# A change to a kernel

A Trainium2 kernel in raw Bass. Each change is traced through the code before it is run; then its result is given, and at the end why.

## The inputs

From the reference program:

~~~python
D_MODEL = 1024
BATCH = 1
SEQ = 256
DEPTH = 2
HEAD_DIM = 64
ROT_DIM = HEAD_DIM // 4
ROPE_THETA = 500000.0
A_HEADS = D_MODEL // HEAD_DIM
A_KV_HEADS = 4
A_GROUP = A_HEADS // A_KV_HEADS
CMP_BLOCK = 32
CMP_STRIDE = 16
CMP_HID = 256
SLC_BLOCK = 64
N_SEL = 16
NSA_WIN = 512
Q_BLOCK = 128
A_Q = A_HEADS * HEAD_DIM
A_KV = A_KV_HEADS * HEAD_DIM
A_SPLITS = tuple(A_Q + i * A_KV for i in range(7))
A_IN = A_Q + 6 * A_KV + 3 * A_HEADS
B_HEADS = D_MODEL // HEAD_DIM
B_KV_HEADS = 2
B_GROUP = B_HEADS // B_KV_HEADS
SWA_WIN = 128
SWA_BLOCK = 128
B_Q = B_HEADS * HEAD_DIM
B_KV = B_KV_HEADS * HEAD_DIM
D_FF = 2816
N_EXPERTS = 8
TOP_K = 2
D_FF_EXPERT = 3584
MOE_BLOCK = 128
N_A_LAYERS = DEPTH // 2
N_B_LAYERS = DEPTH - N_A_LAYERS
N_DENSE = (DEPTH + 1) // 2
N_MOE = DEPTH // 2
ALPHA = (2 * DEPTH) ** 0.25
BETA = (8 * DEPTH) ** -0.25
LN_EPS = 1e-5
NEG = -1e30
FORCE = 1e9
kernel_name = "yoco_nsa_swa_sink_moe_deepnorm"
_drawn_inputs = setup_inputs
def setup_inputs(seed: int = 0) -> dict:
    key = jax.random.key(seed)
    ks = jax.random.split(key, 20)
    f32 = jnp.float32
    nrm = lambda k, shape, s: jax.random.normal(k, shape, f32) * s
    return {
        "x": nrm(ks[0], (BATCH, SEQ, D_MODEL), 1.0),
        "positions": jnp.arange(SEQ, dtype=jnp.int32)[None, :] + jax.random.randint(ks[1], (BATCH, 1), 0, 4096, dtype=jnp.int32),
        "w_in_a": nrm(ks[2], (N_A_LAYERS, D_MODEL, A_IN), D_MODEL ** -0.5),
        "w_out_a": nrm(ks[3], (N_A_LAYERS, A_Q, D_MODEL), BETA * A_Q ** -0.5),
        "cmp_pos": nrm(ks[4], (N_A_LAYERS, 2, CMP_BLOCK, HEAD_DIM), 0.1),
        "cmp_w1": nrm(ks[5], (N_A_LAYERS, 2, CMP_BLOCK * HEAD_DIM, CMP_HID), (CMP_BLOCK * HEAD_DIM) ** -0.5),
        "cmp_w2": nrm(ks[6], (N_A_LAYERS, 2, CMP_HID, HEAD_DIM), CMP_HID ** -0.5),
        "w_kv_shared": nrm(ks[7], (D_MODEL, 2 * B_KV), D_MODEL ** -0.5),
        "w_q_b": nrm(ks[8], (N_B_LAYERS, D_MODEL, B_Q), D_MODEL ** -0.5),
        "w_out_b": nrm(ks[9], (N_B_LAYERS, B_Q, D_MODEL), BETA * B_Q ** -0.5),
        "sinks_b": nrm(ks[10], (N_B_LAYERS, B_HEADS), 0.5),
        "ln_g": 1.0 + nrm(ks[11], (DEPTH, 2, D_MODEL), 0.02),
        "ln_b": nrm(ks[12], (DEPTH, 2, D_MODEL), 0.02),
        "dense_w_in": nrm(ks[13], (N_DENSE, D_MODEL, 2 * D_FF), D_MODEL ** -0.5),
        "dense_w_out": nrm(ks[14], (N_DENSE, D_FF, D_MODEL), BETA * D_FF ** -0.5),
        "moe_router": nrm(ks[15], (N_MOE, D_MODEL, N_EXPERTS), D_MODEL ** -0.5),
        "moe_w_in": nrm(ks[16], (N_MOE, N_EXPERTS, D_MODEL, 2 * D_FF_EXPERT), D_MODEL ** -0.5),
        "moe_w_out": nrm(ks[17], (N_MOE, N_EXPERTS, D_FF_EXPERT, D_MODEL), BETA * D_FF_EXPERT ** -0.5),
    }
def setup_inputs(seed=0):
    import zlib
    import numpy as np
    out = dict(_drawn_inputs(seed))
    spreads = {}
    factors = {'cmp_pos': 3.519, 'sinks_b': 8.0}
    for name, (base, spread) in spreads.items():
        noise = np.random.default_rng([zlib.crc32(name.encode()), seed]).standard_normal(out[name].shape)
        drawn = base * np.exp(spread * noise) if base else spread * noise
        out[name] = __import__('jax').numpy.asarray(drawn.astype(out[name].dtype))
    for name, factor in factors.items():
        out[name] = (out[name] * factor).astype(out[name].dtype)
    return out
~~~

## The kernel

This version passes the check below. Parts that the changes do not touch are left out, as marked.

~~~python
from contextlib import ExitStack
import concourse.bass as bass
from concourse import mybir
from concourse.bass import ds
F32 = mybir.dt.float32
F32R = mybir.dt.float32r
BF16 = mybir.dt.bfloat16
I32 = mybir.dt.int32
ALU = mybir.AluOpType
ACT = mybir.ActivationFunctionType
X = mybir.AxisListType.X
P = 128
SEQ, D, HD = 256, 1024, 64
NT = SEQ // P
DC = D // P
# ... lines 16 to 21 left out
FF, FFE, NE = 2816, 3584, 8
# ... lines 23 to 27 left out
UNIT = 2048
# ... lines 29 to 60 left out
EXPERT = [(kind, half, c) for half in range(2) for kind in "gu" for c in range(DC)]
# ... lines 62 to 71 left out
LAST_G = [EXPERT.index(("g", half, DC - 1)) for half in range(2)]
LAST_U = [EXPERT.index(("u", half, DC - 1)) for half in range(2)]
ROWS_AT, FIRST_ROWS_AT = 20, 30
PUT_AT = LAST_U[0]
def attention_jobs(order, nbr):
    jobs = []
    for pb, tiles in enumerate(order):
        left = {tt: [(b, h0) for h0 in range(0, 4, 512 // (nbr * P * (tt + 1))) for b in range(2)] for tt in range(NT)}
        size = {tt: len(left[tt]) for tt in range(NT)}
        for t in tiles:
            if t in "xy":
                jobs.append(("cmp", 0, 0, "xy".index(t), 0, 16, 32, False, False))
                continue
# ... lines 85 to 89 left out
JOBS_A = attention_jobs(("11001111x00y11", "001100111111"), 2)
# ... lines 91 to 102 left out
STAGED_A, LATE_A = (4, 6), (6, 8)
# ... lines 104 to 111 left out
N_DENSE = FF // 256
TURNS = {"cmpkv": 2, "slckv": 1, "winkv": 1, "gate": 1, "q0": 2, "q1": 2, "kv": 1, "qb0": 1, "qb1": 1}
def decoder_kernel(nc, x, positions, w_in_a, w_out_a, cmp_pos, cmp_w1, cmp_w2, w_kv_shared, w_q_b, w_out_b,
                   sinks_b, ln_g, ln_b, dense_w_in, dense_w_out, moe_router, moe_w_in, moe_w_out, out):
    ctx = ExitStack()
    with ctx:
        def sb(name, shape, dt=F32):
            return ctx.enter_context(nc.sbuf_tensor(name, shape, dt))
        def sem(name):
            return ctx.enter_context(nc.semaphore(name))
# ... lines 122 to 125 left out
        earlier = sb("earlier", [P, P], BF16)
# ... lines 127 to 143 left out
        router = sb("router", [P, DC, NE])
        router32 = sb("router32", [P, DC, 32])
# ... lines 146 to 194 left out
        hTh, slot9 = place(("hTh", [P, DC, SEQ], F32R), ("slot9", [P, UNIT], F32))
        hTl = place(("hTl", [P, DC, SEQ], F32R))
        hTf = slot9[:, :].rearrange("p (c n) -> p c n", c=DC)
        arena, arena_r = place(("arena", [P, 12800], F32), ("arena_r", [P, 12800], F32R))
        def room(at, *shape, of=None):
# ... lines 200 to 202 left out
            v = (arena if of is None else of)[:, at:at + n]
# ... lines 204 to 224 left out
        actTh = room(0, FF // P, SEQ, of=arena_r)
        actTl = room(5632, FF // P, SEQ, of=arena_r)
        silu = room(11264, 2, 512)
        xgT = room(0, DC, CAP)
        xg = room(768, GROUPS, 256)
        act = room(1536, GROUPS, BLOCK)
        actT = room(2880, 2, GROUPS, CHUNKS, 32)
        ysb = room(5568, GROUPS, 256)
        pick = room(6336, NT, CAP)
        put = room(6528, NT, GROUPS, P)
        putT = room(7296, GROUPS, NT, P)
        hp = room(2880, NT, DC, P)
        parts = room(4928, NT, P)
# ... lines 238 to 244 stand in the diff
        first_landed = sem("first_landed")
        posr_landed = sem("posr_landed")
        half_rounded = sem("half_rounded")
        half_split = sem("half_split")
        used = sem("used")
        x_landed = [sem(f"x_landed{tt}") for tt in range(NT)]
        pos_landed = sem("pos_landed")
        small_landed = sem("small_landed")
        ln_landed = sem("ln_landed")
        ident_ready = sem("ident_ready")
# ... lines 255 to 262 left out
        high = sem("high")
# ... lines 264 to 292 left out
        silu_ready = sem("silu_ready")
        act_ready = sem("act_ready")
# ... lines 295 to 342 left out
        e_in = moe_w_in[0].rearrange("e (p c) (m n) -> e p c m n", c=DC, n=HALF)
# ... lines 344 to 346 left out
        def start_item(sp, n):
# ... lines 348 to 350 left out
            if kind == "in_a":
                w = min(512, A_IN - 512 * c)
                depth = 4 if w == 512 else DC
# ... lines 354 to 364 left out
            elif kind == "dense_in":
                at = k * FF + 256 * c
                sp.dma_start(slot.rearrange("p (c n) -> p c n", c=DC), d_in[:, :, at:at + 256]).then_inc(sig, 32)
            elif kind == "dense_out":
                sp.dma_start(slot.rearrange("p (c n) -> p c n", c=2), d_out[:, 2 * k:2 * k + 2, :]).then_inc(sig, 32)
            elif kind == "kv":
                sp.dma_start(slot.rearrange("p (c n) -> p c n", c=DC), kv_w).then_inc(sig, 32)
# ... lines 372 to 375 left out
        def size_of(n):
            return DC * 48 if n < N_FIRST and ITEMS[n][:2] == ("in_a", 5) else UNIT
        BEFORE = [32 * sum(1 for n in range(N_FIRST) if n % RING == s) for s in range(RING)] + [0] * (SLOTS - RING)
        def out_bank(proj, j):
# ... lines 380 to 383 left out
            return (j - len(proj) + (2 if proj is PROJ_A else 0)) % 4
# ... lines 385 to 392 left out
        def expert_used(eng, i, k):
            eng.wait_ge(used, N_FIRST + k + 1 + PER_EXPERT * i)
        def moved(eng, n):
            if n >= 0:
                mine = [m for m in range(n + 1) if MOVER[m] == MOVER[n]]
                eng.wait_ge(moved_v if MOVER[n] == "v" else moved_a, len(mine))
# ... lines 399 to 402 left out
        T_JA = T_HID + 1
        def number_turns(start, jobs, late, each):
            of_jobs, of_late = [], []
            for i in range(len(jobs) + LAG):
                ahead = jobs is JOBS_B and i == AHEAD_B
# ... lines 408 to 417 left out
        job_a, late_a, T_H1 = number_turns(T_JA, JOBS_A, LATE_A, TURNS["q1"])
        first_a += late_a
        T_H2 = T_H1 + 4
# ... lines 421 to 433 left out
        for of_jobs, jobs in ((job_a, JOBS_A), (job_b, JOBS_B)):
            for i, job in enumerate(jobs):
                MOVER[of_jobs[i]] = "a" if job[0] == "main" and job[3] and i % 4 in ((0, 2) if jobs is JOBS_A else (0, 1, 2)) else "v"
# ... lines 437 to 439 left out
        for first, banks, movers in ((T_X, (4, 5, 6, 7), "vvvv"), (T_H1, (4, 5, 6, 7), "aavv"),
                                     (T_H2, (0, 1, 4, 6), "aavv"), (T_H3, (4, 5, 6, 7), "aavv")):
# ... lines 442 to 445 left out
        def _(sp):
# ... lines 447 to 464 left out
            for n in range(3, N_FIRST):
                if n >= RING and whole(n - RING):
                    sp.wait_ge(used, n - RING + 1)
# ... lines 468 to 470 left out
            def expert_item(i, k, expert, first=False):
# ... lines 472 to 474 left out
                if not first or before >= 0:
                    sp.wait_ge(used, N_FIRST + before + 1 + PER_EXPERT * i)
# ... lines 477 to 482 left out
                else:
                    sp.wait_ge(used, N_FIRST)
# ... lines 485 to 525 left out
        def _(pool):
# ... lines 527 to 595 left out
            pool.tensor_scalar(pre[:, :, :], h[:, :, :], ALPHA, None, ALU.mult).then_inc(e_added, 1)
# ... lines 597 to 615 left out
        def _(act_e):
# ... lines 617 to 621 left out
            def split_weights(upto):
                upto = min(upto, N_FIRST)
                for n in range(n_round[0], upto):
# ... lines 625 to 627 left out
                    if n >= SPLITS:
                        act_e.wait_ge(used, halves_last(n) + 1)
# ... lines 630 to 632 left out
            def turn_h(first, tt):
                for q in range(2):
                    n = 2 * tt + q
                    act_e.wait_ge(turned, first + n + 1)
                    act_e.activation(hTh[:, 4 * q:4 * q + 4, tt * P:tt * P + P],
                                     bank[TBANK[first + n]][:, :].rearrange("p (c n) -> p c n", c=4), ACT.Copy)\
                         .then_inc(high, 1)
# ... lines 640 to 655 left out
            def stage_part(j, proj, base, nturn, last):
                kind, _, tt, w = proj[j]
                if j == len(proj) - NT:
                    act_e.wait_ge(late_done, 1 if proj is PROJ_A else 2)
                else:
                    act_e.wait_ge(used, last[j // NT] + 1)
# ... lines 662 to 715 left out
            def projections(proj, base, first, last, upto):
                for m in range(upto):
# ... lines 718 to 723 left out
                    if m == 1 and proj is PROJ_A:
# ... lines 725 to 732 left out
            act_e.wait_ge(used, n_cmp + 1)
# ... lines 734 to 756 left out
            def attention(jobs, base, mbase, of_jobs, n_out, acc_base, swa, along):
# ... lines 758 to 767 left out
                for i in range(len(jobs) + LAG_V + 1):
# ... lines 769 to 798 left out
                    if i > LAG_V:
                        _, pb, _, tt, _, _, _, _, closes = jobs[i - LAG_V - 1]
                        if closes:
                            act_e.wait_ge(summed, mbase + mains(jobs, i - LAG_V))
                            act_e.activation(hTh[:, 4 * pb:4 * pb + 4, tt * P:tt * P + P],
# ... lines 804 to 809 left out
            def move_low(first, k):
                for q in range(2):
                    act_e.wait_ge(lowered, 2 * k + q + 1)
                    act_e.activation(hTl[:, 4 * q:4 * q + 4, 0:P],
                                     bank[TBANK[first + q]][:, :].rearrange("p (c n) -> p c n", c=4), ACT.Copy)\
                         .then_inc(moved_a, 1)
            def permute(tt):
                act_e.wait_ge(h_ready, 8 + 2 * tt + 2)
                act_e.activation(hp[:, tt, :, :], h[:, tt, :].rearrange("p (q c) -> p c q", c=DC), ACT.Copy).then_inc(permuted, 1)
# ... lines 819 to 843 left out
                    if k:
                        split_weights((AT["q_b"], N_FIRST)[k - 1] + 2)
                    turn_h(first, 1)
                    load_norm(k + 1)
            attention(JOBS_A, 0, 0, job_a, AT["out_a"], 0, False, along_a)
            split_weights(AT["out_a"] + 5)
            norm_part(0, T_H1)
            for c in range(N_DENSE + 1):
                if c < N_DENSE:
                    n = AT["dense_in"] + 2 * c
                    split_weights(n + 1 + SPLITS)
# ... lines 855 to 861 stand in the diff
                            for tt in range(NT):
                                preload(4 + 2 * half + tt, tt, half)
                    if c == 3:
                        act_e.wait_ge(zeros_ready, 1)
                        for half in range(2):
                            act_e.dma_start(xb.rearrange("(s p) n -> p s n", p=P)[:, :, 512 * half:512 * half + 512],
                                            zeros.rearrange("p (s n) -> p s n", s=1).to_broadcast([P, GROUPS * NE * CAP // P, 512]))\
                                 .then_inc(zero_filled, 16)
                if c >= 1:
                    act_e.wait_ge(act_ready, c)
                    act_e.activation(actTh[:, 2 * c - 2:2 * c, :],
                                     silu[:, (c - 1) % 2, :].rearrange("p (a n) -> p a n", a=2), ACT.Copy)\
                         .then_inc(act_high, 1)
            split_weights(AT["dense_out"] + N_DENSE + 1)
# ... lines 876 to 890 left out
            def gate_half(i, half):
# ... lines 892 to 896 left out
                for s in range(GROUPS):
                    act_e.activation(act[:, s, :], bank[s][:, 0:BLOCK], ACT.Silu).then_inc(e_silu, 1)
# ... lines 899 to 930 left out
        def _(pe):
# ... lines 932 to 938 left out
            def product(out_, lhs, rhs, start, stop):
                (lh, ll), (rh, rl) = lhs, rhs
                pe.matmul(out_, lh, rh, start=start, stop=False, skip_group_check=True)
                pe.matmul(out_, ll, rh, start=False, stop=False, skip_group_check=True)
                return pe.matmul(out_, lh, rl, start=False, stop=stop, skip_group_check=True)
            def both(n, depth, size=UNIT):
                return [part(n, tile, size).rearrange("p (c n) -> p c n", c=depth) for tile in (wh, wl)]
            def turn(n, sources):
                before = [m for m in range(n) if TBANK[m] == TBANK[n]]
                if before:
                    moved(pe, before[-1])
# ... lines 950 to 969 left out
            def project_part(m, proj, n, first_item, tt):
                w = proj[NT * m][3]
                depth = 4 if w == 512 else DC
                if n == 0:
                    pe.wait_ge(half_split, 1)
                    moved(pe, T_X + 2 * tt)
                else:
                    ready(n)
                if n == 1:
                    moved(pe, T_X + 3)
                wts = both(n, depth, DC * w if w < 256 else UNIT)
                for c in range(depth):
# ... lines 982 to 984 left out
                    lhs = [t[:, cc_, tt * P:tt * P + P] for t in (hTh, hTl)]
                    ins = product(bank[out_bank(proj, NT * m + tt)][:, 0:w], lhs, [t[:, c, :] for t in wts],
                                  cc_ == 0, cc_ == DC - 1)
                if tt == NT - 1:
                    ins.then_inc(used, 1)
                elif NT * m >= len(proj) - NT and n > first_item:
                    ins.then_inc(late_done, 1)
            def project_gates(n):
                ready(n)
                wts = both(n, DC, DC * 48)
                for c in range(DC):
                    ins = product(bank[0][0:48, 0:SEQ], [t[:, c, :] for t in wts], [t[:, c, :] for t in (hTh, hTl)],
                                  c == 0, c == DC - 1)
                ins.then_inc(used, 1)
# ... lines 999 to 1015 left out
            def bank_free(b, before):
                moved(pe, [n for n in range(before) if TBANK[n] == b][-1])
# ... lines 1018 to 1051 left out
            for k in range(2):
# ... lines 1053 to 1055 left out
                for j in range(8):
                    for kv in range(2):
# ... lines 1058 to 1060 left out
                        if j == 7:
                            ins.then_inc(used, 1)
# ... lines 1063 to 1067 left out
            def along_a(i):
# ... lines 1069 to 1074 left out
                if i == 2:
                    there = bank[TBANK[T_HID]]
                    moved(pe, T_HID)
# ... lines 1078 to 1095 left out
            def attention(jobs, base, mbase, of_jobs, acc_base, n_out, along, late, late_at, mix_at, first):
                for i in range(len(jobs) + LAG_V):
# ... lines 1098 to 1102 left out
                    if i < len(jobs) and jobs[i][0] == "cmp":
# ... lines 1104 to 1107 left out
                        moved(pe, late_a[tt])
                        moved(pe, late_a[tt] + 1)
                        mask = cmpmask[:, tt, :].rearrange("p (a n) -> p a n", a=1).to_broadcast([P, 16, 32])
                        pe.matmul(sc[:, :].rearrange("p (k n) -> p k n", k=16), identb[:, :], mask,
                                  start=True, stop=False, skip_group_check=True)
                        for r in range(8):
                            ins = pe.matmul(sc[:, 64 * r:64 * r + 64], qT[:, r, tt * P:tt * P + P],
                                            kcbd[:, r // 4, :, :].rearrange("p b n -> p (b n)"),
                                            start=False, stop=(r == 7), skip_group_check=True)
                        ins.then_inc(scored, 1)
                    elif i < len(jobs) and jobs[i][2] == 0:
                        _, pb, _, tt, h0, nh, w, opens, _ = jobs[i]
                        nbr = 512 // (nh * w)
                        if nbr == 1 and pb and opens:
                            moved(pe, late_b[tt])
# ... lines 1123 to 1128 left out
                        for b in range(2):
                            if i + b >= 4:
                                pe.wait_ge(expd, base + i + b - 3)
                            elif jobs is JOBS_A and i + b == 2:
                                pe.wait_ge(cmp_act, 1)
                            pe.matmul(score_bank(jobs, i + b)[:, :].rearrange("p (k n) -> p k n", k=nh * nbr)[:, :, w - wm:],
                                      identb[:, :], mask, start=True, stop=False, skip_group_check=True)
                        for k in range(nh):
                            for b in range(2):
                                half = slice(64 * b, 64 * b + 64)
                                keys = kT[half, pb, :, 0:w] if nbr == 2 else kT[half, 0, 0:1, 0:w]
                                ins = pe.matmul(score_bank(jobs, i + b)[:, k * nbr * w:(k + 1) * nbr * w]
                                                .rearrange("p (a n) -> p a n", a=nbr),
                                                qrT[half, 4 * pb + h0 + k, tt * P:tt * P + P], keys,
                                                start=False, stop=(k == nh - 1), skip_group_check=True)
# ... lines 1144 to 1146 left out
                    ahead = jobs is JOBS_B and i == AHEAD_B
                    if i in late_at and ahead:
                        late(late_at.index(i))
                    if LAG <= i < len(jobs) + LAG:
                        j = i - LAG
                        if by_pool(jobs[j]):
                            pe.wait_ge(normed, (0 if jobs is JOBS_A else pooled(JOBS_A, len(JOBS_A))) + pooled(jobs, j + 1))
                        else:
                            pe.wait_ge(normed_v, base - (0 if jobs is JOBS_A else pooled(JOBS_A, len(JOBS_A)))
# ... lines 1156 to 1159 left out
                    if i >= LAG_V and jobs[i - LAG_V][0] == "main" and jobs[i - LAG_V][2] == 1:
# ... lines 1161 to 1165 left out
                        moved(pe, of_jobs[j - 1])
                        moved(pe, of_jobs[j])
# ... lines 1168 to 1176 left out
                        for a, c in blocks:
                            for b in range(2):
                                ins = pe.matmul(acc[64 * b:64 * b + 64, h0 * P:(h0 + nh) * P].rearrange("p (k n) -> p k n", k=nh),
                                                vz[:, c, a, pb if nbr == 2 else 0, 64 * b:64 * b + 64], pair[b][:, a, c, :, :],
                                                start=(opens and (a, c) == blocks[0]),
                                                stop=(closes and nbr == 1 and (a, c) == blocks[-1]), skip_group_check=True)
                                if (a, c) == blocks[-1] and not (b and closes and nbr == 2):
                                    ins.then_inc(summed, 1)
                        if closes and nbr == 2:
                            moved(pe, of_jobs[[n for n, x in enumerate(jobs) if x[0] == "cmp"][tt]])
                            for r in range(4):
                                ins = pe.matmul(acc[:, r * P:r * P + P], vblk[:, pb, r % 2, :], pcT[tt][:, 2 * pb + r // 2, :],
                                                start=False, stop=(r == 3), skip_group_check=True)
                            ins.then_inc(summed, 1)
                    if jobs is JOBS_A and i in late_at:
                        turn_second(len(PROJ_A) - NT + late_at.index(i), first_a)
                mix_part(n_out, 0, 1, 1)
            def mix_part(n0, k, half, tt):
# ... lines 1195 to 1199 left out
                wts = both(n, 4)
                for r in range(4):
                    lhs = [t[:, 4 * k + r, tt * P:tt * P + P] for t in (hTh, hTl)]
                    ins = product(bank[2 * half + tt][:, :], lhs, [t[:, r, :] for t in wts],
                                  (half == 0 and k == 0 and r == 0), (k == 1 and r == 3))
                if tt == NT - 1:
                    ins.then_inc(used, 1)
# ... lines 1207 to 1213 left out
            def next_h(k, first, tt):
                for n in range(2 * tt, 2 * tt + 2):
# ... lines 1216 to 1218 left out
                    if before:
                        moved(pe, before[-1])
                    for c in range(4):
                        ins = pe.matmul(bank[TBANK[first + n]][:, c * P:c * P + P],
                                        h[:, tt, (4 * q + c) * P:(4 * q + c + 1) * P], ident[:, :], is_transpose=True,
                                        start=(c == 0), stop=(c == 3), skip_group_check=True)
                    ins.then_inc(turned, 1)
            def lower_h(k, first):
                pe.wait_ge(nident_ready, 1)
                for q in range(2):
                    pe.wait_ge(high, 4 * (k + 1) + q + 1)
                    pe.matmul(bank[TBANK[first + q]][:, :].rearrange("p (c n) -> p c n", c=4), nident[:, :],
                              hTh[:, 4 * q:4 * q + 4, 0:P], start=False, stop=True, skip_group_check=True)\
                      .then_inc(lowered, 1)
            def route(tt):
                pe.wait_ge(router_wide, 1)
                for c in range(DC):
# ... lines 1236 to 1242 left out
                    ins = pe.matmul(bank[0][32 * j:32 * j + 32, tt * P:tt * P + P], router32[:, c, :],
                                    hTf[:, c, tt * P:tt * P + P], start=(tt == 0 and c < 4), stop=(c >= 4),
                                    skip_group_check=True)
                ins.then_inc(tile_routed, 1)
            def add_parts():
                for tt in range(NT):
                    pe.wait_ge((parts_a, parts_v)[tt], 1)
                    ins = pe.matmul(bank[4][:, tt * NE:tt * NE + NE], parts[:, tt, :], quads[:, :], start=True, stop=True,
                                    skip_group_check=True)
                ins.then_inc(routed, 1)
            moved(pe, T_HID - 1)
            moved(pe, T_HID - 2)
            attention(JOBS_A, 0, 0, job_a, 0, AT["out_a"], along_a, late_a_turn, LATE_A, MIX_A, T_JA)
            mix_out(AT["out_a"], 4)
            next_h(0, T_H1, 0)
            keep_warm(7, 1)
            lower_h(0, T_H1)
            keep_warm(7, 7)
# ... lines 1261 to 1291 stand in the diff
                    [(c, tt) for tt in range(NT) for c in range(N_DENSE - 2, N_DENSE)]:
                n = AT["dense_out"] + c
                if tt == 0:
# ... lines 1295 to 1300 stand in the diff
                                      [t[:, 2 * c + j, tt * P:tt * P + P] for t in (actTh, actTl)],
                                      [t[:, j, 512 * half:512 * half + 512] for t in wts],
                                      False, (c == N_DENSE - 1 and j == 1))
                    if tt == NT - 1 and half == 1:
                        ins.then_inc(used, 1)
                    elif c == N_DENSE - 1:
                        ins.then_inc(mixed, 1)
            next_h(1, T_H2, 0)
            keep_warm(3, 1)
            lower_h(1, T_H2)
            out_banks_free(0, len(PROJ_A))
            moved(pe, T_H2)
# ... lines 1313 to 1315 left out
            moved(pe, T_H2 + 2)
            project_part(0, PROJ_B, FIRST_B[0], FIRST_B[0], 1)
            moved(pe, T_H2 + 1)
            project_part(0, PROJ_B, LAST_B[0], FIRST_B[0], 0)
            moved(pe, T_H2 + 3)
# ... lines 1321 to 1331 left out
            moved(pe, T_JB - 1)
            moved(pe, T_JB - 2)
# ... lines 1334 to 1351 left out
            def gather():
                pe.wait_ge(e_pick, 1)
                pe.wait_ge(permuted, NT)
                for c in range(DC):
                    for tt in range(NT):
                        ins = pe.matmul(bank[2 + c // 4][:, (c % 4) * CAP:(c % 4) * CAP + CAP], hp[:, tt, c, :],
                                        pick[:, tt, :], start=(tt == 0), stop=(tt == NT - 1), skip_group_check=True)
                    if c % 4 == 3:
                        ins.then_inc(e_gathered, 1)
            def turn_put():
# ... lines 1362 to 1366 left out
                for s in range(GROUPS):
                    for tt in range(NT):
                        ins = pe.matmul(bank[7][:, 256 + s:257 + s], put[:, tt, s, :], gate_col[:, tt, :],
                                        start=(tt == 0), stop=(tt == NT - 1), skip_group_check=True)
                ins.then_inc(e_putT, 1)
            def put_back():
                for tt in range(NT):
                    for s in range(GROUPS):
# ... lines 1375 to 1378 left out
                        for j in range(4):
# ... lines 1380 to 1382 left out
                            ins = pe.matmul(bank[4 * tt + j][:, 0:256], putT[rows, s, tt, :], ysb[rows, s, :], start=False,
                                            stop=(s == GROUPS - 1), skip_group_check=True)
                            if s == GROUPS - 1:
                                ins.then_inc(e_back, 1)
            def expert_step(i, last=False):
                pe.wait_ge(e_first, 1)
                pe.wait_ge(e_x, i + 1)
                for k, (kind, half, c) in enumerate(EXPERT):
# ... lines 1391 to 1402 left out
                    if kind == "o":
                        for m in range(2):
                            for s in range(GROUPS):
                                for j in range(4):
                                    ins = pe.matmul(bank[6 + s // 2][32 * j:32 * j + 32, 256 * (s % 2):256 * (s % 2) + 256],
                                                    actT[:, half, s, 2 * c + m, :], slot[:, 1024 * m + 256 * j:1024 * m + 256 * j + 256],
                                                    start=(half == 0 and c == 0 and m == 0 and s != 1),
                                                    stop=(half == 1 and c == CHUNKS // 2 - 1 and m == 1), skip_group_check=True)
                    else:
                        for s in range(GROUPS):
                            for j in range(4):
                                ins = pe.matmul(bank[s + GROUPS * (kind == "u")][32 * j:32 * j + 32, 0:BLOCK],
                                                xgT[:, c, 32 * s:32 * s + 32], slot[:, BLOCK * j:BLOCK * j + BLOCK],
                                                start=(c == 0), stop=(c == DC - 1), skip_group_check=True)
                    ins.then_inc(used, 1)
# ... lines 1418 to 1432 left out
        def _(dve):
# ... lines 1434 to 1439 left out
            def split_weights(upto):
                upto = min(upto, N_FIRST)
                for n in range(n_split[0], upto):
                    if whole(n):
                        continue
# ... lines 1445 to 1457 left out
            def turn_h(first):
                for n in range(4):
                    tt, q = n // 2, n % 2
                    n_high[0] += 1
                    if MOVER[first + n] == "a":
                        continue
                    dve.wait_ge(high, n_high[0])
                    there = (slice(None), slice(4 * q, 4 * q + 4), slice(tt * P, tt * P + P))
                    dve.tensor_tensor(hTl[there], bank[TBANK[first + n]][:, :].rearrange("p (c n) -> p c n", c=4),
                                      hTh[there].bitcast(F32), ALU.subtract).then_inc(moved_v, 1)
# ... lines 1468 to 1479 left out
            for tt in range(NT):
                step(dve.tensor_scalar(ang[:, 0, tt, :], freq[:, :], pos_f[:, tt:tt + 1], None, ALU.mult))
            a, turns, r = ang[:, 0, :, :], ang[:, 1, :, :], ang[:, 2, :, :]
            step(dve.tensor_scalar(turns, a, 0.15915494309189535, 12582912.0, ALU.mult, ALU.add))
            step(dve.tensor_scalar(turns, turns, 12582912.0, None, ALU.subtract))
            for part in TWO_PI_PARTS:
                step(dve.scalar_tensor_tensor(out=a, in0=turns, scalar=-part, in1=a, op0=ALU.mult, op1=ALU.add))
            step(dve.tensor_scalar(turns, a, 3.1415925, -3.1415925, ALU.min, ALU.max))
            step(dve.tensor_scalar(r, turns, -1.0, None, ALU.mult))
            step(dve.tensor_tensor(r, turns, r, ALU.max))
            dve.tensor_scalar(r, r, -1.0, 1.5707963267948966, ALU.mult, ALU.add).then_inc(trig_in, 1)
            dve.wait_ge(trig, 2)
            dve.tensor_copy(cc[:, :, 8:16], cc[:, :, 0:8])
            step(dve.tensor_scalar(ss[:, :, 8:16], ss[:, :, 0:8], -1.0, None, ALU.mult))
# ... lines 1494 to 1538 left out
            def take_turned(j, proj, first):
                kind, _, tt, _ = proj[j]
                cols = slice(tt * P, tt * P + P)
                for t, n in enumerate(turns_of(proj, first, j)):
# ... lines 1543 to 1562 left out
                    else:
                        pb = int(kind[-1])
                        ins = dve.tensor_scalar(qrT[:, 4 * pb:4 * pb + 4, cols], four, SCALE, None, ALU.mult)
                    ins.then_inc(moved_v, 1)
            def build_cmp_in():
                moved(dve, first_a[2] - 1)
                moved(dve, first_a[2] - 2)
# ... lines 1570 to 1578 left out
            def projections(proj, base, first, last, upto):
                for m in range(upto):
# ... lines 1581 to 1586 left out
                    if proj is PROJ_A:
# ... lines 1588 to 1623 left out
            def attention(jobs, base, mbase, of_jobs, n_out, swa, heads, along):
                at = SPLIT_B if swa else SPLIT_A
                for i in range(len(jobs) + LAG_V + 1):
# ... lines 1627 to 1648 left out
                    if 1 <= i <= len(jobs):
# ... lines 1650 to 1652 left out
                        if kind == "cmp":
# ... lines 1654 to 1657 left out
                            step(dve.tensor_tensor(weights, weights,
                                                   gates[:, tt, 0:16].rearrange("p (a b r) -> p a r b", a=2, b=2), ALU.mult))
                            dve.tensor_tensor(e, e, sumc[:, tt, :].rearrange("p (k n) -> p k n", n=1).to_broadcast([P, 16, w]),
                                              ALU.mult).then_inc(normed_v, 1)
                        else:
# ... lines 1663 to 1666 left out
                            else:
# ... lines 1668 to 1670 left out
                                ins = dve.tensor_tensor(weights, weights, gates[:, tt, 16:48].rearrange("p (a g) -> p g a", a=2)
                                                        [:, g_at:g_at + nh, :], ALU.mult)
                            if by_pool(jobs[i - 1]):
                                ins.then_inc(weighed, 1)
                            else:
                                step(ins)
                                e = ex[(i - 1) % (LAG + 1)].rearrange("p (k n) -> p k n", n=w)
                                dve.tensor_tensor(e, e, rg[:, r8, 0:n4].rearrange("p (k n) -> p k n", n=1)
                                                  .to_broadcast([P, n4, w]), ALU.mult).then_inc(normed_v, 1)
# ... lines 1680 to 1696 left out
                    if i > LAG_V and jobs[i - LAG_V - 1][8]:
# ... lines 1698 to 1701 left out
                        dve.tensor_tensor(hTl[there], bank[6 + tt][:, :].rearrange("p (r n) -> p r n", r=4),
                                          hTh[there].bitcast(F32), ALU.subtract).then_inc(heads_out, 1)
# ... lines 1704 to 1706 left out
            def add_mix(b, tt, half):
                cols = slice(512 * half, 512 * half + 512)
                step(dve.scalar_tensor_tensor(out=pre[:, tt, cols], in0=h[:, tt, cols], scalar=ALPHA,
                                              in1=bank[b][:, :], op0=ALU.mult, op1=ALU.add))
                chained(dve.bn_stats(stats[:, tt, half, :], pre[:, tt, cols]))
            def center(tt, sums):
# ... lines 1713 to 1715 left out
                for at, src in sums:
                    cols = slice(at, at + src.shape[1])
                    chained(dve.scalar_tensor_tensor(out=pre[:, tt, cols], in0=src, scalar=mv[:, tt, 0:1],
                                                     in1=lnp[:, 0, cols], op0=ALU.subtract, op1=ALU.mult))
            def scale(k, tt):
                dve.wait_ge(std_ready, NT * k + tt + 1)
                step(dve.reciprocal(std[:, tt, 1:2], std[:, tt, 0:1]))
                for q in range(2):
                    cols = slice(512 * q, 512 * q + 512)
                    dve.scalar_tensor_tensor(out=h[:, tt, cols], in0=pre[:, tt, cols], scalar=std[:, tt, 1:2],
                                             in1=lnp[:, 1, cols], op0=ALU.mult, op1=ALU.add).then_inc(h_ready, 1)
            def norm(k, banks, mixes, after, first, whole):
                split_weights(after + 2)
                dve.wait_ge(ln_landed, 32 * (k + 1))
                for tt in range(NT):
                    sums = []
                    for half in range(2):
                        if tt == 0:
                            dve.wait_ge(mixed, mixes + half + 1)
                        elif half:
                            dve.wait_ge(used, after + 1)
                        elif k == 1:
                            dve.wait_ge(mixed, mixes + 3)
                        else:
                            dve.wait_ge(used, after)
# ... lines 1741 to 1746 left out
                            sums.append((512 * half, pre[:, tt, 512 * half:512 * half + 512]))
                    center(tt, sums)
                    scale(k, tt)
                if k < 2:
                    turn_h(first)
            attention(JOBS_A, 0, 0, job_a, AT["out_a"], False, 0, along_a)
            split_weights(AT["out_a"] + 4)
            norm(0, ((0, 1), (2, 3)), 0, AT["out_a"] + 3, T_H1, (1,))
            for c in range(N_DENSE + 1):
                if c < N_DENSE:
                    n = AT["dense_in"] + 2 * c + 1
# ... lines 1758 to 1764 stand in the diff
                    there = (slice(None), slice(2 * c - 2, 2 * c), slice(None))
                    dve.tensor_tensor(actTl[there], silu[:, (c - 1) % 2, :].rearrange("p (a n) -> p a n", a=2),
                                      actTh[there].bitcast(F32), ALU.subtract).then_inc(act_low, 1)
            norm(1, ((4, 5), (6, 7)), 2, AT["dense_out"] + N_DENSE - 1, T_H2, (0, 1))
            projections(PROJ_B, len(PROJ_A), first_b, LAST_B, 2)
            for tt in range(NT):
                take_turned(len(PROJ_B) - 2 * NT + tt, PROJ_B, first_b)
            attention(JOBS_B, len(JOBS_A), mains(JOBS_A, len(JOBS_A)), job_b, AT["out_b"], True, 4, along_b)
            split_weights(N_FIRST)
            norm(2, ((0, 1), (2, 3)), 5, AT["out_b"] + 3, T_H3, (1,))
# ... lines 1775 to 1794 left out
            for tt in tiles:
                chained(dve.scalar_tensor_tensor(out=tmp[:, tt, :], in0=logits[:, tt, :], scalar=highest[:, tt, 1:2],
                                                 in1=order[:, tt, :], op0=ALU.is_ge, op1=ALU.mult))
# ... lines 1798 to 1815 left out
            step(dve.scalar_tensor_tensor(out=at_rank, in0=bank[7][:, 0:NT * NE].rearrange("p (t e) -> p t e", t=NT), scalar=1.0,
                                          in1=sel, op0=ALU.add, op1=ALU.mult))
# ... lines 1818 to 1825 left out
            dve.tensor_scalar(turns_i[:, :], cnt[:, 1:2], float(NE), float(NE - 1), ALU.mult, ALU.add)\
               .then_inc(plan_ready, 1)
            for r in range(1, GROUPS):
                step(dve.tensor_scalar(best if r == 1 else tmp, at_rank, float(r * CAP), float(NE * CAP - CAP), ALU.is_gt, ALU.mult))
# ... lines 1830 to 1832 left out
            for k, chosen in enumerate((pick1, pick2)):
                step(dve.tensor_tensor(rest, best, chosen, ALU.mult))
# ... lines 1835 to 1839 left out
            def up_half(i, half):
                expert_used(dve, i, LAST_U[half])
                for s in range(GROUPS):
                    dve.wait_ge(e_silu, GROUPS * (2 * i + half) + s + 1)
                    ins = dve.tensor_tensor(act[:, s, :], act[:, s, :], bank[GROUPS + s][:, 0:BLOCK], ALU.mult)
# ... lines 1845 to 1849 left out
            def last_gates(i):
# ... lines 1851 to 1853 left out
                step(dve.tensor_tensor(g2, egap, g1, ALU.mult))
                step(dve.tensor_tensor(gw, pick1, g1.to_broadcast(wide), ALU.mult))
                step(dve.tensor_tensor(tmp, pick2, g2.to_broadcast(wide), ALU.mult))
# ... lines 1857 to 1865 left out
                step(dve.tensor_scalar(bound[:, :], cnt[:, 1:2], float(NE * CAP), float(NE * CAP - CAP), ALU.mult, ALU.add))
                step(dve.tensor_scalar(there_f[:, :, :, :], rows_f[:, :, :, :], bound[:, :], None, ALU.is_lt))
                step(dve.tensor_tensor(there_g[:, 0, :, :], there_f[:, 0, :, :], g1, ALU.mult))
                step(dve.tensor_tensor(there_g[:, 1, :, :], there_f[:, 1, :, :], g2, ALU.mult))
                step(dve.tensor_tensor(there_f[:, :, :, :], there_f[:, :, :, :], rows_f[:, :, :, :], ALU.mult))
                dve.tensor_copy(there_i[:, :, :, :], there_f[:, :, :, :]).then_inc(there_ready, 1)
            def sum_rows():
                dve.wait_ge(e_added, 1)
                for tt in range(NT):
                    dve.wait_ge(found, 32 * tt + 32)
                    for nth in range(2):
                        for half in range(2):
# ... lines 1878 to 1880 left out
                            dve.scalar_tensor_tensor(out=pre[:, tt, cols], in0=h[:, nth, cols], scalar=there_g[:, nth, tt, :],
                                                     in1=pre[:, tt, cols], op0=ALU.mult, op1=ALU.add).then_inc(summed_rows, 1)
            def expert_step(i, last=False):
# ... lines 1884 to 1893 left out
                if last:
                    expert_used(dve, i, PER_EXPERT - 1)
                    dve.wait_ge(y_stored, 64 * i + 1)
                    dve.tensor_scalar(ysb[:, 2, :], bank[7][:, 0:256], gate_slot[:, 2:3], None, ALU.mult).then_inc(e_scaled_2, 1)
                else:
                    dve.wait_ge(xg_landed, 64 * i + 64)
                    for s in range(GROUPS):
                        ins = dve.transpose(xgT[:, :, 32 * s:32 * s + 32], xg[:, s, :].rearrange("p (x c) -> p c x", c=DC))
# ... lines 1902 to 1932 left out
~~~

## The check

Each version is built for the chip and then run in the instruction-level simulator with its race detector on. The run must end, and the outputs must be finite and agree with the reference within bounds. A version can fail by a data race, a semaphore race, a deadlock, NaN or inf, wrong values, a read of memory that it has not written, or a refusal by the build. The simulator fills memory that was never written with NaN and refuses most reads of bytes that still belong to an earlier tile.

## Change 1, to the kernel above

~~~diff
--- before.py
+++ after.py
@@ -238,7 +238,8 @@
         zeros = room(12288, 512)
         slot_at = [ring[:, s, :] for s in range(RING)] + [room(8192, UNIT), room(10240, UNIT), slot9[:, :]]
         slot_at += [t[:, n, :] for t in (whs, wls) for n in range(SPLITS)]
-        bank = [ctx.enter_context(nc.psum_tensor(f"bank{i}", [P, 512], F32)) for i in range(8)]
+        psum = ctx.enter_context(nc.psum_tensor("bank", [P, 8, 512], F32))
+        bank = [psum[:, i, :] for i in range(8)]
         landed = [sem(f"landed{i}") for i in range(SLOTS)]
         rounded = sem("rounded")
         split = sem("split")
@@ -855,7 +856,8 @@
                     act_e.wait_ge(used, n + 1)
                     if c >= 2:
                         act_e.wait_ge(act_low, c - 1)
-                    act_e.activation(silu[:, c % 2, :], bank[2 * (c % 2)][:, :], ACT.Silu).then_inc(silu_ready, 1)
+                    act_e.activation(silu[:, c % 2, :].rearrange("p (j n) -> p j n", j=2),
+                                     psum[:, 0:2, 0:256], ACT.Silu).then_inc(silu_ready, 1)
                     if c == 2:
                         moved(act_e, T_H1 + 3)
                         for half in range(2):
@@ -1261,31 +1263,33 @@
             next_h(0, T_H1, 1)
             keep_warm(3, 2)
             for c in range(N_DENSE):
-                if c >= 2:
-                    pe.wait_ge(act_ready, c - 1)
                 for gu in range(2):
+                    if c >= 1:
+                        pe.wait_ge((silu_ready, act_ready)[gu], c)
                     n = AT["dense_in"] + 2 * c + gu
                     ready(n)
                     wts = both(n, DC)
-                    for j in range(2):
-                        if c == 0 and gu == 0 and j == 0:
-                            for k in range(DC):
-                                if k % 4 == 0:
-                                    pe.wait_ge(high, 4 + 3 + k // 4)
-                                for t in wts:
-                                    pe.matmul(bank[0][:, 0:256], t[:, k, 0:P], hTh[:, k, :], start=(k == 0 and t is wts[0]),
-                                              stop=False, skip_group_check=True)
-                            for k in range(DC):
-                                if k % 4 == 0:
-                                    moved(pe, T_H1 + k // 4)
-                                    moved(pe, T_H1 + 2 + k // 4)
-                                pe.matmul(bank[0][:, 0:256], wts[0][:, k, 0:P], hTl[:, k, :], start=False, stop=(k == DC - 1),
-                                          skip_group_check=True)
-                            continue
+                    outs = [bank[2 * gu + j][:, 0:256] for j in range(2)]
+                    first = c == 0 and gu == 0
+                    for k in range(DC):
+                        if first and k % 4 == 0:
+                            pe.wait_ge(high, 4 + 3 + k // 4)
+                        for t in wts:
+                            for j in range(2):
+                                pe.matmul(outs[j], t[:, k, P * j:P * j + P], hTh[:, k, :], start=(k == 0 and t is wts[0]),
+                                          stop=False, skip_group_check=True)
+                        if not first:
+                            for j in range(2):
+                                ins = pe.matmul(outs[j], wts[0][:, k, P * j:P * j + P], hTl[:, k, :], start=False,
+                                                stop=(k == DC - 1), skip_group_check=True)
+                    if first:
                         for k in range(DC):
-                            ins = product(bank[2 * (c % 2) + gu][:, 256 * j:256 * j + 256],
-                                          [t[:, k, P * j:P * j + P] for t in wts], [t[:, k, :] for t in (hTh, hTl)],
-                                          k == 0, k == DC - 1)
+                            if k % 4 == 0:
+                                moved(pe, T_H1 + k // 4)
+                                moved(pe, T_H1 + 2 + k // 4)
+                            for j in range(2):
+                                ins = pe.matmul(outs[j], wts[0][:, k, P * j:P * j + P], hTl[:, k, :], start=False,
+                                                stop=(k == DC - 1), skip_group_check=True)
                     ins.then_inc(used, 1)
             pe.wait_ge(preloaded, 2 + 4)
             for c, tt in [(c, tt) for c in range(N_DENSE - 2) for tt in range(NT)] +\
@@ -1295,6 +1299,16 @@
                     ready(n)
                     pe.wait_ge(act_low, c + 1)
                 wts = both(n, 2)
+                if c < N_DENSE - 1:
+                    for j in range(2):
+                        acts = [t[:, 2 * c + j, tt * P:tt * P + P] for t in (actTh, actTl)]
+                        for lhs, t in ((acts[0], wts[0]), (acts[1], wts[0]), (acts[0], wts[1])):
+                            for half in range(2):
+                                ins = pe.matmul(bank[4 + 2 * half + tt][:, :], lhs, t[:, j, 512 * half:512 * half + 512],
+                                                start=False, stop=False, skip_group_check=True)
+                    if tt == NT - 1:
+                        ins.then_inc(used, 1)
+                    continue
                 for half in range(2):
                     for j in range(2):
                         ins = product(bank[4 + 2 * half + tt][:, :],
@@ -1758,7 +1772,8 @@
                     split_weights(n + SPLITS)
                     dve.wait_ge(silu_ready, c + 1)
                     dve.wait_ge(used, n + 1)
-                    dve.tensor_tensor(silu[:, c % 2, :], silu[:, c % 2, :], bank[2 * (c % 2) + 1][:, :], ALU.mult)\
+                    gated = silu[:, c % 2, :].rearrange("p (j n) -> p j n", j=2)
+                    dve.tensor_tensor(gated, gated, psum[:, 2:4, 0:256], ALU.mult)\
                        .then_inc(act_ready, 1)
                 if c >= 1:
                     dve.wait_ge(act_high, c)
~~~

### Trace

1. Hunks in order.
 - Allocation: eight tensors `bank{i}` become one `psum` of [128, 8, 512] F32, with `bank[i] = psum[:, i, :]`.
 - ScalarE: silu of chunk c reads `psum[:, 0:2, 0:256]` instead of one whole bank.
 - TensorE dense_in: gate halves j go to banks 0, 1 and up halves to banks 2, 3. The waits become `silu_ready`/`act_ready` ≥ c, and the j loop moves inside k.
 - TensorE dense_out: for c < 10 the half loop moves inside; touches banks 4–7 and `used`.
 - VectorE: the product reads `psum[:, 2:4, 0:256]`.

2. Allocation: does it fit, and do the old uses still work? One partition holds 8·512·4 = 16384 bytes, which is all of PSUM and exactly what the eight tensors took. Row i starts at 2048·i bytes, so each `bank[i]` is one physical bank. The integer index drops a dimension, as `ring[:, s, :]` does in `slot_at`, whose entries are later sliced and rearranged again. Printed uses such as `bank[b][:, :]`, `bank[0][0:48, 0:SEQ]` and `bank[4 * tt + j][:, 0:256]` only slice. Uses in left-out lines cannot be checked. On the printed lines the views keep their meaning.

3. ScalarE operand: is a read over two banks legal? The pattern is [128 partitions, step 512 × 2, step 1 × 256], fp32. Dim 0 alone gives the partitions; the later step of 512 stays inside the tensor's row of 4096. The Trainium skill's advanced-details page says trn2 allows several PSUM banks to be read by one instruction. The output `silu[:, c % 2, :]` as (2, 256) has the same shape. Column order is j·256 + n, as before, so the later `actTh` copy with `a=2` still receives j = a.

4. Which banks did the previous phase leave busy when c = 0 starts? Out_a's mix lies in banks 0–3, with `bank[2 * half + tt]`. The old c = 0 touched banks 0 and 1; the new one touches 2 and 3 as well, so is anything still reading those? PE first does `pe.wait_ge(high, 4 + 3 + k // 4)`, that is 7. ScalarE reaches 7 in `turn_h(first, tt)` for tt = 1, after `turned` for tile 1. Those transposes read `h[:, 1, ...]`, which `scale(0, 1)` writes after `add_mix`/`center` of both tiles and after `std_ready`. The wait on `h_ready` in `next_h` is in left-out lines, but the transpose's data need it. Bank readers of out_a therefore precede the wait of 7. `keep_warm(3, 2)` is PE's own work, and the up product starts bank 3 afresh.

5. Accumulation groups: can interleaving j clear another group's bits? Order for c = 0, gu = 0, k = 0: high weights j = 0 into bank 0 with start, j = 1 into bank 1 with start; then low weights into both without start. `t is wts[0]` is true once per k, since `both` returns two distinct views. A start clears one 2 KiB bank on its quadrants, and each j owns its bank, so no clear hits the other group. In the old layout both halves shared a bank, where this interleaving would have failed; the new layout removes that. Both banks get their stop at k = 7 in the hTl pass. For c = 1 the start comes again at k = 0 in every bank, so nothing accumulates onto chunk 0.

6. First-pass inputs: hTh at k < 4 needs `high` 7 and at k ≥ 4 needs 8, as before. The hTl pass waits `moved` T_H1, T_H1+2, then T_H1+1, T_H1+3. The j = 1 half formerly followed these waits; its hTl matmuls now also lie after them, and its hTh matmuls need only `high`. The gu = 1 product runs later on the same queue, after all of these. The three products per k (high·high, low·high, high·low) are all present, in both branches.

7. Bank reuse. The removed wait is `act_ready >= c - 1` for c ≥ 2.
 - c = 1: gate waits `silu_ready` ≥ 1, the completion of silu 0, sole reader of banks 0 and 1. Up waits `act_ready` ≥ 1, the completion of product 0, sole reader of banks 2 and 3.
 - c = 5: the values are 5 and 5.
 - c = 10: they are 10 and 10.
 Each semaphore gets one increment per chunk from one engine in the printed lines. Reads wait `used` ≥ n + 1 with n the gate item for ScalarE and the up item for VectorE; that increment is on the last matmul, after both halves, and the PSUM and TensorE pages say matmuls complete in program order. Of banks 0 to 3, PE writes only 2 and 3 while ScalarE reads 0 and 1, and only 0 and 1 while VectorE reads 2 and 3. ScalarE on 0, 1 with VectorE on 2, 3 share no bank.

8. Do the new waits close a cycle? Gate(c) needs silu(c-1). Silu(c-1) needs gate(c-1) used and, from c-1 ≥ 2, `act_low` ≥ c-2. That increment comes in VectorE trip c-2 after `act_high` c-2, which ScalarE gives in trip c-2 before silu(c-1). Up(c) needs product(c-1), which needs silu(c-1) and up(c-1). Everything points to earlier chunks.
 Weight splitting: ScalarE's `split_weights(n + 1 + SPLITS)` in trip c-1 rounds up to item gate(c-1)+SPLITS, whose halves by name are last used by gate(c-1), and the next line waits for that same use. VectorE's trip c asks for items up to up(c)+SPLITS-1, freed by gate(c), which needs silu(c-1) and weights split before trip c. `halves_last`'s body is left out; nothing printed shows a loop.

9. VectorE operand: `gated` is [128, 2, 256] in SBUF, the other input is PSUM, so one tensor input from PSUM, within the rule of the PSUM page. The output is in place, with the same pattern. Gate j in `silu` columns 256j meets up j in bank 2 + j: values match.

10. dense_out. The order is (0,0), (0,1), … (8,1), (9,0), (10,0), (9,1), (10,1). Trip (0,0): `ready(n)`, `act_low` ≥ 1, then for each j the pairs (high, high), (low, high), (high, low) into banks 4 and 6; this is `product`'s set. At tt = 1 banks 5 and 7, then one `used`. Trip (9,0): no increment, as in the old code, since `elif c == N_DENSE - 1` is false. Trip (9,1): `used`. Trips (10, ·) keep the old path: `mixed` at (10,0) twice and (10,1) half 0, `used` at the end. So `mixed` goes 2 → 5 and `norm(1, …, 2, …)` waits 3, 4, 5 as before. Every start is False on banks preloaded behind `preloaded` 6, and the order within each bank is unchanged; stop stays on c = 10.

11. What follows on banks 0–3? `next_h(1, T_H2, 0)` uses banks 0 and 1, `keep_warm(3, 1)` bank 3. PE has by then waited `act_low` ≥ 11 at (10,0). That lies after VectorE's product 10 (`act_ready` 11, awaited by ScalarE before `act_high` 11), and the product lies after silu 10. All four banks are read out.

12. Weighing. The riskiest new access is gate chunk c + 1 overwriting banks 0 and 1 with no double buffer; `pe.wait_ge((silu_ready, act_ready)[gu], c)` orders it after the only reader, for each pair of banks. Step 5's interleaved starts are safe because each half has its own bank. Remaining doubt lies in unseen uses of `bank` as a handle and in left-out split code. The forecast is that the version should pass.

Verdict before the run: it passes the check (chance of passing: 88 in 100).

### Result

The version passed the check. It also gave the right result on a Trainium2 chip.

## Why change 1 passed

A near version failed with a data race:

~~~text
PsumBankConflict: PSUM bank conflict (core 0): PE WRITE(bank) and the earlier Activation READ(bank) both use PSUM bank 0, partitions 0-31, and nothing orders them: the earlier instruction is Activation instruction #151 and engine PE is only synchronized with Activation instructions through #149.
Prior Instruction I-1476 : ACT Activation wait:S[used]>=20 out=[dt.float32@arena_61_set+11264:[[12800, 128], [1, 512]]] in=[dt.float32@bank_set:[[4096, 128], [512, 2], [1, 256]], 0, 1, 0] func=ActivationFunctionType.Silu  update:S[silu_ready]++1
[cut]
~~~

From that version to this one:

~~~diff
--- before.py
+++ after.py
@@ -858,5 +858,5 @@
                         act_e.wait_ge(act_low, c - 1)
                     act_e.activation(silu[:, c % 2, :].rearrange("p (j n) -> p j n", j=2),
-                                     psum[:, 0:2, 256 * (c % 2):256 * (c % 2) + 256], ACT.Silu).then_inc(silu_ready, 1)
+                                     psum[:, 0:2, 0:256], ACT.Silu).then_inc(silu_ready, 1)
                     if c == 2:
                         moved(act_e, T_H1 + 3)
@@ -1264,11 +1264,11 @@
             keep_warm(3, 2)
             for c in range(N_DENSE):
-                if c >= 2:
-                    pe.wait_ge(act_ready, c - 1)
                 for gu in range(2):
+                    if c >= 1:
+                        pe.wait_ge((silu_ready, act_ready)[gu], c)
                     n = AT["dense_in"] + 2 * c + gu
                     ready(n)
                     wts = both(n, DC)
-                    outs = [bank[2 * gu + j][:, 256 * (c % 2):256 * (c % 2) + 256] for j in range(2)]
+                    outs = [bank[2 * gu + j][:, 0:256] for j in range(2)]
                     first = c == 0 and gu == 0
                     for k in range(DC):
@@ -1774,5 +1774,5 @@
                     dve.wait_ge(used, n + 1)
                     gated = silu[:, c % 2, :].rearrange("p (j n) -> p j n", j=2)
-                    dve.tensor_tensor(gated, gated, psum[:, 2:4, 256 * (c % 2):256 * (c % 2) + 256], ALU.mult)\
+                    dve.tensor_tensor(gated, gated, psum[:, 2:4, 0:256], ALU.mult)\
                        .then_inc(act_ready, 1)
                 if c >= 1:
~~~

The exposed place is gate chunk c + 1. All gate chunks now use banks 0 and 1, so PE would overwrite what ScalarE's silu of chunk c is still reading. `pe.wait_ge((silu_ready, act_ready)[gu], c)` prevents that. For c = 1 the gate matmuls wait for `silu_ready` 1, which comes with the completion of silu 0, and for c = 10 they wait for 10.

The near version alternated columns, `256 * (c % 2)`, inside the same banks, and waited only for `act_ready` ≥ c - 1 from c = 2. Chunk 1's gate therefore had no wait on silu 0. The message names PE writing bank 0 and the earlier Activation Silu, whose input starts at column 0 of two banks, so an even chunk. PE was synchronized only through #149, while the read is #151. The writer was likely the next odd chunk's gate, in columns 256 to 511.

The deciding rule is on the PSUM page and in the message: engines collide by bank × quadrant, and disjoint columns do not help. In the kernel before the change, `bank[2 * (c % 2) + gu]` gave neighbouring chunks different banks, so the `act_ready` wait of c - 1 was enough there. The chip also gave the right result with this version.

The trace in hindsight. The forecast was right. Step 7 decided it: it named silu as the sole reader of banks 0 and 1 and matched it to a completion wait at c = 1, 5 and 10. Recounted: `mixed` 2 to 5, `preloaded` 6, `act_low` 11, and 16384 bytes per partition all agree with the code. Step 4 leaned on the left-out wait in `next_h`, step 8 on the left-out body of `halves_last`, and step 2 left unseen uses of `bank` open. The simulator's pass settles that the build accepts these views and that no deadlock or race turned up there; the chip run adds a right result.

To carry over. When PSUM buffering is changed from alternating banks to reused banks, check that every next write waits for the completion of the last read of the whole bank and quadrant, because alternating columns inside one bank gives no protection.
